# A change to a kernel

A Trainium2 kernel in raw Bass. Each change is traced through the code before it is run; then its result is given, and at the end why.

## The inputs

From the reference program:

~~~python
D_MODEL = 1024
BATCH = 1
SEQ = 256
DEPTH = 2
HEAD_DIM = 64
A_HEADS = 4
IDX_HEADS = 8
IDX_DIM = 64
DSA_TOPK_MAX = 256
DSA_IDX_SCALE = (IDX_HEADS ** -0.5) * (IDX_DIM ** -0.5)
B_HEADS = 4
MOBA_BLOCK = 256
MOBA_TOPK = 3
MOBA_Q_CHUNK = 64
C_HEADS = 8
Q_BLOCK = 128
D_FF = 2816
ROPE_THETA = 10000.0
RMS_EPS = 1e-6
A_WIDTH = A_HEADS * HEAD_DIM
B_WIDTH = B_HEADS * HEAD_DIM
C_WIDTH = C_HEADS * HEAD_DIM
MIX_WIDTH = A_WIDTH + B_WIDTH + C_WIDTH
IN_SIZES = (A_WIDTH, HEAD_DIM, HEAD_DIM, IDX_HEADS * IDX_DIM, IDX_DIM, IDX_HEADS,
            B_WIDTH, B_WIDTH, B_WIDTH,
            C_WIDTH, C_WIDTH, C_WIDTH, C_HEADS, C_WIDTH)
IN_WIDTH = sum(IN_SIZES)
CTX_LEN = 256
GRID_W = 64
N_EVEN = (DEPTH + 1) // 2
N_ODD = DEPTH // 2
EPS = 1e-6
ML_HEADS = 4
ML_DQK = 128
ML_DV = 128
ML_CHUNK = 64
ML_QK_W = ML_HEADS * ML_DQK
ML_W = ML_HEADS * ML_DV
ML_GATES = 4 * ML_HEADS
GLA_HEADS = 4
GLA_DK = 64
GLA_DV = 128
GLA_LR = 16
GLA_TAU = 16.0
GLA_CHUNK = 32
RW_HEAD = 64
def setup_inputs(seed=0):
    out = dict(first_inputs(seed))
    for name, value in second_inputs(seed + 1).items():
        if name != "x":
            out[name + "_2"] = value
    return out
def setup_inputs(seed=0):
    import zlib
    import numpy as np
    out = dict(_drawn_inputs(seed))
    spreads = {}
    factors = {'a_q_norm': 5.354,
     'a_k_norm': 4.771,
     'b_q_norm': 5.813,
     'b_k_norm': 6.247,
     'c_q_norm': 5.351,
     'c_k_norm': 4.983,
     'norm_g_2': 3.111,
     'ffn_conv_b_2': 8.0,
     'ev_conv_b_2': 200.0,
     'ev_gla_b_2': 5.902,
     'ev_head_g_2': 113.06,
     'rw_w1_2': 176.774,
     'rw_w2_2': 172.854,
     'rw_a0_2': 5.859,
     'rw_a1_2': 5.848,
     'rw_a2_2': 5.867,
     'rw_w0_2': 3.816}
    for name, (base, spread) in spreads.items():
        noise = np.random.default_rng([zlib.crc32(name.encode()), seed]).standard_normal(out[name].shape)
        drawn = base * np.exp(spread * noise) if base else spread * noise
        out[name] = jnp.asarray(drawn.astype(out[name].dtype))
    for name, factor in factors.items():
        out[name] = (out[name] * factor).astype(out[name].dtype)
    return out
~~~

## The kernel

This version passes the check below. Parts that the changes do not touch are left out, as marked.

~~~python
from contextlib import ExitStack
from collections import namedtuple
import numpy as np
import concourse.bass as bass
from concourse import mybir
F32 = mybir.dt.float32
F32R = mybir.dt.float32r
ALU = mybir.AluOpType
ACT = mybir.ActivationFunctionType
AX = mybir.AxisListType
E05 = float(np.exp(np.float64(-0.5)))
WS = 2048
# ... lines 13 to 23 left out
        for n, key in enumerate(keys):
# ... lines 25 to 42 left out
        self.eng, self.step, self.steps, self.before = eng, step, 0, None
# ... lines 44 to 54 left out
class Vector(Line):
    def tt(self, o, a, b, op, then=None):
        self.turn()
        self.done(self.eng.tensor_tensor(o, a, b, op), then)
    def tsc(self, o, a, s1, s2, op0, op1, then=None):
        self.turn()
        if op1 is None:
            self.done(self.eng.tensor_scalar(o, a, s1, None, op0), then)
        else:
            self.done(self.eng.tensor_scalar(o, a, s1, s2, op0, op1), then)
    def stt(self, o, a, s, b, op0, op1, then=None):
        self.turn()
        self.done(self.eng.scalar_tensor_tensor(out=o, in0=a, scalar=s, in1=b, op0=op0, op1=op1), then)
    def copy(self, o, i, then=None):
        self.turn()
        self.done(self.eng.tensor_copy(o, i), then)
    def red(self, o, i, op, then=None):
        self.turn()
        self.done(self.eng.tensor_reduce(o, i, AX.X, op), then)
    def peak(self, o, i, then=None):
        self.turn()
        self.done(self.eng.tensor_reduce(o, i, AX.X, ALU.max, negate=True), then)
    def recip(self, o, i, then=None):
        self.turn()
        self.done(self.eng.reciprocal(o, i), then)
    def fill(self, o, v, then=None):
        self.turn()
        self.done(self.eng.memset(o, v), then)
    def top8(self, o, i, then=None):
        self.turn()
        self.done(self.eng.max(o, i), then)
    def drop8(self, o, m8, i, v, then=None):
        self.turn()
        self.done(self.eng.match_replace(o, m8, i, v), then)
    def scan(self, o, a, b, init, op0, op1, then=None):
        self.turn()
        self.done(self.eng.tensor_tensor_scan(o, a, b, init, op0, op1), then)
class Scalar(Line):
    def act(self, o, i, f, then=None, bias=0.0, scale=1.0, total=None):
        self.turn()
        if total is None:
            self.done(self.eng.activation(o, i, f, bias=bias, scale=scale), then)
        else:
            self.done(self.eng.activation(o, i, f, bias=bias, scale=scale, accum_out=total), then)
    def copy(self, o, i, then=None, scale=1.0):
        self.turn()
        self.done(self.eng.activation(o, i, ACT.Copy, scale=scale), then)
class Pool(Line):
    def tt(self, o, a, b, op, then=None):
        self.turn()
        self.done(self.eng.tensor_tensor(o, a, b, op), then)
class Tensor:
    def __init__(self, eng):
        self.eng, self.taken = eng, [()] * 8
    def bank(self, b, *taken_by):
# ... lines 110 to 115 stand in the diff
            ins.then_inc(*then.of.next(then.key))
    def tr(self, o, i, ident, then=None):
        ins = self.eng.transpose(o, i, ident[0:i.shape[0], 0:i.shape[0]])
        if then is not None:
            ins.then_inc(*then.of.next(then.key))
def bc(ap, n):
    return ap.unsqueeze(2).to_broadcast([ap.shape[0], ap.shape[1], n])
def bm(ap, n):
    return ap.unsqueeze(1).to_broadcast([ap.shape[0], n, ap.shape[1]])
# ... lines 125 to 127 left out
def tile_plan(dr):
# ... lines 129 to 131 left out
    def ffn_tiles(i, gu, dn, mod=None):
        for f in range(22):
            plan.append((("gu", i, f), gu[f], WS))
            n, part = mod_parts(f)
            if mod is not None and part < 2:
                mod_tile(mod, 2 * n + part)
# ... lines 138 to 189 left out
    return key[0] in SPLIT and not (key[0:2] == ("gu", 5) and key[2] % 2)
def split_runs(keys):
    runs = [[]]
    for key in keys:
        if key[0] in SPLIT:
# ... lines 195 to 198 left out
def program(nc, dr, out):
    ctx = ExitStack()
    with ctx:
        def sb(name, shape):
            return ctx.enter_context(nc.sbuf_tensor(name, shape, F32))
        def sem(name):
            return ctx.enter_context(nc.semaphore(name))
# ... lines 206 to 210 left out
        psum = ctx.enter_context(nc.psum_tensor("psum", [128, 8, 512], F32))
        def bank(i):
            return psum[:, i, :]
# ... lines 214 to 224 left out
        def at(name, shape, where, dt=F32):
# ... lines 226 to 255 left out
        runs = split_runs([key for key, _, _ in plan])
# ... lines 257 to 265 left out
        for key, _, _ in plan:
# ... lines 267 to 306 left out
        def mms(T, specs, then=None):
            for n, (o, l, r, a, z) in enumerate(specs):
                T.mm(o, l, r, a, z, then if n == len(specs) - 1 else None)
        def trs(T, specs, then=None):
# ... lines 311 to 316 left out
        LATE = (("m", 0), ("f", 1), ("f", 2), ("m", 1), ("f", 3))
# ... lines 318 to 333 left out
        def src_of(q):
# ... lines 335 to 341 left out
            part, w = (1 if q[0] == "c" else 0), q[-1]
# ... lines 343 to 360 left out
        XMAT = [wide[:, 4096 * (1 + i):4096 * (2 + i)] for i in range(2)]
        XT = wide[:, 25856:29952].rearrange("p (k t) -> p k t", k=8)
        x_whole = wide[:, 8192:10240].rearrange("p (k t) -> p k t", k=8)
        ntmp = sb("ntmp", [128, 256])
# ... lines 365 to 389 left out
        def norm_squares(A, q, n, ts=range(2)):
            src = src_of(q)[0]
            sm = nsmall(q)
            for t in ts:
                A.eng.wait_ge(*rows_ready(q, n, t))
                A.act(scratch_of(q)[1], src[:, t, 512 * n:512 * n + 512], ACT.Square, sq_ok(q) if n and t else None,
                      scale=1.0 / 32, total=sm[:, 2 * n + t:2 * n + t + 1])
# ... lines 397 to 403 left out
        def rows_act(A, q, ks):
            scale = src_of(q)[1]
# ... lines 406 to 408 left out
        def rows_dve(D, q, ks):
            scale = src_of(q)[1]
# ... lines 411 to 451 left out
        def row_high(A, q, k):
            src, scale, shift, c0, cols = src_of(q)
# ... lines 454 to 462 left out
        def row_low(D, q, k):
            src, scale, shift, c0, cols = src_of(q)
# ... lines 465 to 477 left out
        def norm_act(A, q):
# ... lines 479 to 481 left out
            src, scale, shift, c0, cols = src_of(q)
# ... lines 483 to 516 left out
        def norm_dve(D, q):
# ... lines 518 to 520 left out
            src, scale, shift, c0, cols = src_of(q)
# ... lines 522 to 535 left out
        def norm_pe(T, q, ks=range(8)):
# ... lines 537 to 575 left out
        def half_products(T, k, cols, b, wt, o, then=None):
# ... lines 577 to 580 left out
        def conv_entry_pe(T):
            tiles = [("gu", 4, f) for f in range(2)]
            def chunk(k, cols):
                for f, key in enumerate(tiles):
                    for half in range(2):
                        b = 2 * f + half
                        if k == 0 and cols == CTX:
                            T.eng.wait_ge(*w_lo[key])
                            T.bank(b, prod_ok[4, f] if half else gate_free(4, f))
                        then = None
                        if k == 7 and cols == LAT:
                            then = w_free(key) if half else gate_mm((4, f))
                        half_products(T, k, cols, b, (high(key), low(key)), 1024 * half + 128 * k, then)
                    if k == 7 and cols == LAT:
                        mod_pe(T, 1, 4, f)
# ... lines 596 to 671 left out
        def ffn_pe(T, i):
# ... lines 673 to 675 left out
            late = norms[0] in LATE
# ... lines 677 to 712 left out
            for f in range(2 if late or i == 4 else 0, 22):
                gate_up(f, range(8))
                if i == 4:
                    n, part = mod_parts(f)
# ... lines 717 to 884 left out
        def conv_taps(D, i, f):
            l, lat0 = i - 4, 256 if i == 4 else 0
            g, a = IMG[:, f % 2, :, :], ACC[:, f % 3, :]
            al = a[:, lat0:lat0 + 256].rearrange("p (r c) -> p r c", r=4)
# ... lines 889 to 1008 left out
        TWO = range(2)
# ... lines 1010 to 1019 left out
        sums = arena[:, 18208:18240].rearrange("p (b h) -> p b h", b=2)
# ... lines 1021 to 1032 left out
        HEADS = ([("a", i, 4 + i // 2, i % 2, 19, V0) for i in range(4)]
# ... lines 1034 to 1073 left out
        def mod_pe(T, l, n, g):
            place, spad, _ = spare_of(l, n)
# ... lines 1076 to 1085 left out
        def mod_turn_pe(T, l, n):
            _, _, mrow = spare_of(l, n)
# ... lines 1088 to 1103 left out
        def mod_vectors(D, l, n):
            place, spad, _ = spare_of(l, n)
# ... lines 1106 to 1116 left out
        def mixer_pe(T, l):
            te = T.eng
            x_hi, x_lo = xh(256), xl(256)
            behind = behind_pe(T, l)
# ... lines 1121 to 1224 left out
        def scores_pe(T, l, it):
# ... lines 1226 to 1234 left out
            for a, hd in enumerate(heads):
                _, _, qi, half, ki, _ = HEADS[hd]
# ... lines 1237 to 1273 left out
        def mixer_act(A, l):
# ... lines 1275 to 1277 left out
            behind = behind_act(A, l)
# ... lines 1279 to 1401 left out
        def mixer_dve(D, l):
# ... lines 1403 to 1406 left out
            behind = behind_dve(D, l)
# ... lines 1408 to 1567 left out
        def gate_squares(A, q, n, js=range(2)):
# ... lines 1569 to 1587 left out
        def gate_mult(D, q, n, js=TWO):
# ... lines 1589 to 1599 left out
        def gate_add(D, q, n, js=range(2)):
# ... lines 1601 to 1687 left out
        KIND = ("ek", "eb", 4, 3, 2, 0, 1)
# ... lines 1689 to 1735 left out
        def ev_entry_pe(T):
            def chunk(c, k, cols):
                key = ("evf", c // 2)
                if k == 0 and cols == CTX:
                    if c % 2 == 0:
                        T.eng.wait_ge(*w_lo[key])
                    T.bank(c, ef_d[c])
                then = None
                if k == 7 and cols == LAT:
                    then = w_free(key) if c % 2 else ef_mm(c // 2)
                half_products(T, k, cols, c, (high(key), low(key)), 256 * k + 128 * (c % 2), then)
# ... lines 1747 to 1868 left out
        def mlstm_values(T, p):
            hd, z, _ = stage_of(p)
# ... lines 1871 to 1881 left out
        def mlstm_pe(T):
# ... lines 1883 to 1908 left out
            for j, ph in STEPS:
                if ph == 0:
                    hd, z, _ = stage_of(j)
# ... lines 1912 to 1924 left out
        def gates_turned(T, z, what):
# ... lines 1926 to 1930 left out
            else:
                b = 6 if z else 5
                T.bank(b, row_a[z])
                te.wait_ge(*row_d[z, "bm"])
# ... lines 1935 to 1996 left out
        def mlstm_dve(D):
# ... lines 1998 to 2017 left out
            for j, ph in STEPS:
                if ph == 0:
                    ve.wait_ge(*ml_mm["bm", j])
# ... lines 2021 to 2045 left out
        def mlstm_factors(D, p):
            hd, z, _ = stage_of(p)
# ... lines 2048 to 2057 left out
        def mlstm_out(D, p):
            hd, z, _ = stage_of(p)
# ... lines 2060 to 2160 left out
        def scores(T, i):
            te = T.eng
            z, hp, kind, u = item(i)
            late, early = (0, 1) if z else (1, 0)
# ... lines 2165 to 2249 left out
        def decayed(D, i):
# ... lines 2251 to 2253 left out
            late, early = (0, 1) if z else (1, 0)
            ex, qt, kt = GEX[i % 2], GQT[i % 2], GKT[i % 2]
            ve.wait_ge(*gl_a["ex", i])
            if i > 1:
                last = KIND[(i - 2) % 7]
                ve.wait_ge(*gl_mm[("kbt", (i - 2) // 7) if last == "ek" else ("kbt", (i - 3) // 7) if last == "eb"
# ... lines 2260 to 2347 left out
        def ev_act(A):
            se = A.eng
            norm_act(A, ("e", 0))
            for c in range(13):
                se.wait_ge(*ef_done(c))
                p = bank(c % 4)
                if c < 8:
                    A.act(q4[:, c, :, :], p.rearrange("p (s t) -> p s t", s=2), ACT.Identity, ef_a(c),
                          scale=cw[:, 1, c:c + 1], bias=P("cb")[:, c:c + 1])
# ... lines 2357 to 2413 left out
        def ev_dve(D):
# ... lines 2415 to 2418 left out
            for c in range(13):
# ... lines 2420 to 2425 left out
                for n, part in mod_behind(c):
                    if part == 2:
# ... lines 2428 to 2450 left out
            for i in LOGS:
                x, a, b = log_parts(i)
                ve.wait_ge(*lsn_a[i])
                D.stt(x, x, 0.0, a, ALU.min, ALU.subtract, lsn_ok(i))
# ... lines 2455 to 2483 left out
        BV = XMAT[0][:, 0:2048].rearrange("p (k t) -> p k t", k=8)
        YZ = XMAT[0][:, 2048:4096].rearrange("p (c k v) -> p c k v", c=4, k=8)
        VZ = XMAT[1].rearrange("p (c k v) -> p c k v", c=8, k=8)
# ... lines 2487 to 2494 left out
        PC = small[:, 96:112]
        bones = C("bones")
        tri2 = C("tri2").rearrange("p (z j) -> p z j", z=2)
        near = C("near").rearrange("p (y j) -> p y j", y=3)
        ms, mi = [C(n).rearrange("p (z j) -> p z j", z=2) for n in ("ms", "mi")]
# ... lines 2500 to 2506 stand in the diff
        def unit(n):
            for x in spare:
                if x[1] + 256 * n <= x[0].shape[1]:
                    x[1] += 256 * n
                    return x[0][:, x[1] - 256 * n:x[1]]
            raise ValueError("no room")
        def blocks(n=1):
# ... lines 2514 to 2522 stand in the diff
        BESIDE_KEYS = {1: 1, 3: 5}
        ITEMS = [(tb, g) for tb in FOUR for g in TWO]
        mix_ok = signal("mix_ok", [(4, k) for k in range(8)] + list(MIXES[1:]))
# ... lines 2526 to 2541 left out
        def chunk(n):
            return n if n < 8 else (3, 2, 1, 0, 7, 6, 5, 4)[n - 8]
        def late(n):
            return chunk(n) >= 4
# ... lines 2546 to 2567 stand in the diff
        sc_mm = [signal(f"sc_mm{g}", scan_keys(mm_names)) for g in TWO]
        sc_a = [signal(f"sc_a{g}", scan_keys(act_names)) for g in TWO]
        sc_d = [signal(f"sc_d{g}", scan_keys(dve_names)) for g in TWO]
        sc_p = [signal(f"sc_p{g}", [(n, x) for n in range(16) for x in ("br", "mj1", "mj2", "mj3")]) for g in TWO]
        on_ok, onr_ok, onn_ok = [signal(n, TWO) for n in ("on_ok", "onr_ok", "onn_ok")]
        yt2_mm, rg_mm, yg_ok = [signal(n, range(8)) for n in ("yt2_mm", "rg_mm", "yg_ok")]
        yc_ok = signal("yc_ok", range(8))
# ... lines 2575 to 2590 stand in the diff
            te.wait_ge(*landed(key))
            w = raw(key)
            s = slice(64 * z, 64 * z + 64)
# ... lines 2594 to 2600 left out
        def decay_pe(T, z):
            for i, (tb, n) in enumerate(ITEMS):
                decay_item_pe(T, z, tb, n, i)
        def decay_act(A, z):
            for i, (tb, n) in enumerate(ITEMS):
                decay_item_act(A, z, tb, n, i)
        def scan_pe(T, g):
# ... lines 2608 to 2637 stand in the diff
                    z, c = n // 8, chunk(n)
                    te.wait_ge(*lw_ok[z, 3, 1])
                    take((n, "cum"))
                    r = slice(64 * (c % 2), 64 * (c % 2) + 64)
                    o = single(g, (n, "cum"))
                    for a in FOUR:
                        for i in TWO:
                            f = 512 * g + 128 * a + 64 * i
                            T.mm(o[64 * i:64 * i + 64, a, :], LW[r, c // 2, f:f + 64], tri2[r, z, 0:64], True, True,
                                 mm((n, "cum")) if a == 3 and i else None)
                if old:
# ... lines 2649 to 2655 stand in the diff
                if old:
                    te.wait_ge(*a_[m, "w"])
                    te.wait_ge(*d_[m, "q3"])
                    one((m, "t1"), (td, ww))
                yield
                if new:
                    te.wait_ge(*d_[n, "ak"])
                    pair((n, "lta"), (al, ka), (ka, al))
                if old:
                    te.wait_ge(*a_[m, "t1"])
                    te.wait_ge(*p_[m, "mj3"])
                    one((m, "t2"), (mj4, us))
# ... lines 2668 to 2720 stand in the diff
            w = raw(("rg2",))
            b = 4 * g + k % 2
            T.bank(b, yc_ok[k])
            T.eng.wait_ge(*onn_ok[g])
            for c in FOUR:
                for i in TWO:
                    p = slice(64 * i, 64 * i + 64)
                    T.mm(bank(b)[p, 64 * c:64 * c + 64], YZ[p, c, k, :], eye[p, :], True, True,
# ... lines 2729 to 2740 left out
        def outputs_act(A, g):
            yield from scan_act(A, g)
            for _ in FOUR:
                yield
        def outputs_dve(D, g):
            yield from scan_dve(D, g)
            for k in range(4 * g, 4 * g + 4):
                y = KK[:, k, 0:256]
                D.eng.wait_ge(*yt2_mm[k])
                D.stt(y, bank(4 * g + k % 2)[:, 0:256], lx[:, 0, k:k + 1], BV[:, k, :], ALU.mult, ALU.add, yc_ok(k))
# ... lines 2751 to 2753 left out
        def scan_act(A, g):
            se = A.eng
            e1, e2, lt, ww, us = [x[g] for x in (SE1, SE2, SLT, SWW, SUS)]
            uu, tq = SUT[g][:, 0], SUT[g][:, 1]
            mm, a_, d_, p_ = sc_mm[g], sc_a[g], sc_d[g], sc_p[g]
# ... lines 2759 to 2777 stand in the diff
                yield
                if old:
                    take(us, (m, "t1"), -1.0)
                yield
                if new:
# ... lines 2783 to 2796 stand in the diff
                yield
                if n == 16:
# ... lines 2799 to 2802 left out
                    yield
                    yield
# ... lines 2805 to 2818 stand in the diff
            hs = slice(4 * g, 4 * g + 4)
            mm, a_, d_, p_ = sc_mm[g], sc_a[g], sc_d[g], sc_p[g]
            for n in ROUNDS:
                new, m = n < 16, n - 1
                yield
                if new:
# ... lines 2825 to 2831 stand in the diff
                             p_((n, "br")))
                yield
                yield
                if new:
                    ge.wait_ge(*a_[n, "lta"])
                    G.tt(SMJ[g], SLT[g], bm(joins[:, z, 0, :], 4), ALU.mult, p_((n, "mj1")))
# ... lines 2838 to 2841 left out
                if new:
                    ge.wait_ge(*mm[n, "m2"])
                    G.tt(SMJ[g], SLT[g], bm(joins[:, z, 1, :], 4), ALU.mult, p_((n, "mj2")))
                    if n:
                        ge.wait_ge(*mm[m, "t2"])
                    G.tt(SM4[g], SLT[g], bm(joins[:, z, 2, :], 4), ALU.mult, p_((n, "mj3")))
# ... lines 2848 to 2850 left out
        def over(x):
            return x.unsqueeze(2).to_broadcast([128, 2, 4, 64])
# ... lines 2853 to 2862 stand in the diff
                new, old, m = n < 16, n > 0, n - 1
# ... lines 2864 to 2922 stand in the diff
                    yield
                    yield
                    ve.wait_ge(*onr_ok[g])
                    for c in FOUR:
                        y = YZ[:, c, hs, :]
                        D.tt(y, y, bc(NR[:, c, hs], 64), ALU.mult, onn_ok(g) if c == 3 else None)
# ... lines 2929 to 2948 stand in the diff
                next(one)
            both(one, other)
# ... lines 2951 to 2966 left out
        def feature(T, i, k, x, cols, taken):
# ... lines 2968 to 2970 left out
            T.bank(k % 4, taken)
# ... lines 2972 to 2975 left out
        def head_sums(T, k):
# ... lines 2977 to 2980 left out
            T.mm(bank(6)[0:16, :], hs[:, 14 - 2 * k:30 - 2 * k], SQUARES[k % 6], k == 0, k == 7, rw_mm(("kk", k)))
        def rwkv_pe(T):
# ... lines 2983 to 3005 left out
            for k in range(8):
# ... lines 3007 to 3009 left out
                for j in (2 * k - 8, 2 * k - 7) if k > 3 else ():
                    T.bank(4 + j % 4, n4_ok[j])
                    for a in TWO:
                        T.mm(bank(4 + j % 4)[64 * a:64 * a + 64, :], ident[0:16, 2 * j + a:2 * j + a + 1].to_broadcast([16, 64]),
# ... lines 3014 to 3019 left out
            for i, (tb, g) in enumerate(ITEMS):
# ... lines 3021 to 3061 left out
        def rwkv_act(A):
# ... lines 3063 to 3076 left out
            for k in range(8):
                se.wait_ge(*tile_done(1, k))
                A.act(KK[:, k, :], bank(k % 4), ACT.Identity, scale=kv[:, 0, k:k + 1])
                if k > 5:
                    se.wait_ge(*rw_mm["kk", k - 6])
                A.act(SQUARES[k % 6], bank(k % 4), ACT.Square, rw_act(("kk", k)), scale=kv[:, 0, k:k + 1])
# ... lines 3083 to 3094 left out
            for i, (tb, g) in enumerate(ITEMS):
# ... lines 3096 to 3106 left out
        def low_act(A, i):
# ... lines 3108 to 3111 left out
            elif i == 5:
                A.act(GS, bank(b)[:, 0:256], ACT.Sigmoid, rw_act(("low", i)))
            else:
# ... lines 3115 to 3123 stand in the diff
                D.stt(to[:, k, :], XX[:, k, lo:512], mu[:, i, k:k + 1], XT[:, k, lo:512], ALU.mult, ALU.add,
                      mix_ok(i) if k == 7 else None)
        def receptance_block(D, k):
# ... lines 3127 to 3132 left out
        def rwkv_dve(D):
            ve = D.eng
            gates_end(D, GATES[2], GATES[3], RAW)
            D.tsc(okv, kv[:, 1, :], -1.0, 1.0, ALU.mult, ALU.add)
            for q, n in enumerate((1, -1, 1, -1)):
                a, b = max(n, 0), 256 + min(n, 0)
                ve.wait_ge(*xh_ok[RAW[0], 2 * q + 1])
                D.tt(XX[:, 2 * q:2 * q + 2, a:b], XT[:, 2 * q:2 * q + 2, a - n:b - n], XT[:, 2 * q:2 * q + 2, a:b], ALU.subtract)
                e = 0 if n > 0 else 255
                D.tsc(XX[:, 2 * q:2 * q + 2, e:e + 1], XT[:, 2 * q:2 * q + 2, e:e + 1], -1.0, None, ALU.mult, None)
            for c in FOUR:
# ... lines 3144 to 3147 left out
                D.tt(d[:, :, a:b], s[:, :, a - n:b - n], s[:, :, a:b], ALU.subtract)
                D.tsc(d[:, :, e:e + 1], s[:, :, e:e + 1], -1.0, None, ALU.mult, None)
                D.stt(XM[0][:, c, :], XX[:, c, :], mu[:, 4, c:c + 1], XT[:, c, :], ALU.mult, ALU.add, mix_ok((4, c)))
            for q, n in ((2, 64), (3, -64)):
                ve.wait_ge(*xh_ok[RAW[1], 2 * q + 1])
                a, b = 256 + max(n, 0), 512 + min(n, 0)
                D.tt(XX[:, 2 * q:2 * q + 2, a:b], XT[:, 2 * q:2 * q + 2, a - n:b - n], XT[:, 2 * q:2 * q + 2, a:b], ALU.subtract)
                e = 256 if n > 0 else 448
                D.tsc(XX[:, 2 * q:2 * q + 2, e:e + 64], XT[:, 2 * q:2 * q + 2, e:e + 64], -1.0, None, ALU.mult, None)
                for k in (2 * q, 2 * q + 1):
                    D.stt(XM[0][:, k, :], XX[:, k, :], mu[:, 4, k:k + 1], XT[:, k, :], ALU.mult, ALU.add, mix_ok((4, k)))
# ... lines 3159 to 3161 left out
            for k in range(8):
                ve.wait_ge(*rw_act["kk", k])
                D.tsc(K[:, k, :], AK[:, k, :], kv[:, 1, k:k + 1], okv[:, k:k + 1], ALU.mult, ALU.add)
# ... lines 3165 to 3171 left out
            D.tsc(ROOTS, ROOTS, 1e-12, None, ALU.max, None)
# ... lines 3173 to 3187 left out
            for k in range(8):
                D.stt(BV[:, k, :], R[:, k, :], kv[:, 2, k:k + 1], K[:, k, 256:512], ALU.mult, ALU.mult, rw_dve(("rk", k)))
# ... lines 3190 to 3213 left out
        def _(eng):
# ... lines 3215 to 3229 left out
        def _(eng):
# ... lines 3231 to 3244 left out
        def _(eng):
# ... lines 3246 to 3264 left out
        def _(eng):
# ... lines 3266 to 3278 left out
        def _(eng):
# ... lines 3280 to 3315 left out
    off, at = {}, 0
# ... lines 3317 to 3334 left out
    at = 0
# ... lines 3336 to 3348 left out
    at, pos = 0, {}
# ... lines 3350 to 3467 left out
    at, s = 0, {}
# ... lines 3469 to 3487 left out
~~~

## The check

Each version is built for the chip and then run in the instruction-level simulator with its race detector on. The run must end, and the outputs must be finite and agree with the reference within bounds. A version can fail by a data race, a semaphore race, a deadlock, NaN or inf, wrong values, a read of memory that it has not written, or a refusal by the build. The simulator fills memory that was never written with NaN and refuses most reads of bytes that still belong to an earlier tile.

## Change 1, to the kernel above

~~~diff
--- before.py
+++ after.py
@@ -110,6 +110,10 @@
         for tick in self.taken[b]:
             self.eng.wait_ge(*tick)
         self.taken[b] = taken_by
+    def pair(self, b, tick):
+        for t in self.taken[b] + tuple(t for t in self.taken[b + 1] if t not in self.taken[b]):
+            self.eng.wait_ge(*t)
+        self.taken[b] = self.taken[b + 1] = (tick,)
     def mm(self, o, l, r, a, z, then=None):
         ins = self.eng.matmul(o, l, r, start=a, stop=z)
         if then is not None:
@@ -2500,7 +2504,7 @@
         joins = C("joins").rearrange("p (z m j) -> p z m j", z=2, m=3)
         eye = C("eye")
         hs = C("hs")
-        PAIR = eye.unsqueeze(1).unsqueeze(1).to_broadcast([128, 2, 4, 64])
+        EYES = eye.unsqueeze(1).to_broadcast([128, 4, 64])
         lx = P("lnx").rearrange("p (i k) -> p i k", i=2)
         LEAD = 5
         spare = [[x, 0] for x in [wide[:, 25344:33024]] + [ring[:, i, :] for i in range(3)]]
@@ -2514,9 +2518,10 @@
             if n == 1:
                 return unit(1).rearrange("p (k t) -> p k t", k=4)
             return unit(2).rearrange("p (y k t) -> p y k t", y=2, k=4)
-        STFT, SIT, SUT, SATB, SRAB, SKA, SRH = [[blocks(2) for _ in TWO] for _ in range(7)]
+        SUT = [unit(3).rearrange("p (y k t) -> p y k t", y=3, k=4) for _ in TWO]
+        STFT, SATB, SRAB, SKA, SRH = [[blocks(2) for _ in TWO] for _ in range(5)]
         SE1 = [unit(2)[:, 0:264].rearrange("p (k t) -> p k t", k=4) for _ in TWO]
-        SAL, SBE, SE2, SLT, SMJ, SM4, STD, SMT, SWW, SUS = [[blocks() for _ in TWO] for _ in range(10)]
+        SAL, SBE, SE2, SLT, SMJ, SM4, STD, SMT, SWW, SUS, SIT = [[blocks() for _ in TWO] for _ in range(11)]
         ST = unit(2).rearrange("p (k v) -> p k v", k=8)
         MIXES = (4, 2, 1, 5, 0, 3)
         LOW = {4: ("ra1", 64, 0), 1: ("rw1", 128, 4), 5: ("rg1", 128, 5)}
@@ -2546,22 +2551,22 @@
         def feeds(n):
             return n % 8 < 7
         def mm_names(n):
-            new, m = n < 16, n - 1
-            return ([(n, "cum")] * new + [(m, "w"), (m, "t1")] * (n > 0) + [(n, "lta")] * new + [(m, "t2")] * (n > 0)
-                    + [(n, "n2")] * new + [(m, "us")] * (n > 0) + [(n, "n3"), (n, "n4")] * new
-                    + [(m, "s")] * (n > 0 and feeds(m)) + [(m, "y")] * (n > 0 and late(m))
-                    + [(n, x) for x in ("p", "f0", "m2", "q2", "mt", "m3")] * new
-                    + [(n, "fab")] * (new and feeds(n)) + [(n, "q3")] * new + [(n, "rab")] * (new and late(n)))
+            new, m, z = n < 16, n - 1, n == 16
+            return ([(n, "cum")] * new + [(m, "wv")] * (n > 0 and m % 8 > 0) + [(m, "w"), (m, "t1")] * (n > 0) + [(n, "lta")] * new
+                    + [(m, "t2")] * (n > 0) + [(n, "n2")] * new + [(m, "us")] * (n > 0) + [(m, "yv"), (m, "y")] * z + [(n, "n4"), (n, "n3"), (n, "p")] * new
+                    + [(m, "yv"), (m, "y")] * (n > 0 and late(m) and new) + [(n, "m2")] * new + [(m, "s")] * (n > 0 and feeds(m))
+                    + [(n, "q2v"), (n, "q2")] * new + [(n, "rab")] * (new and late(n)) + [(n, x) for x in ("m3", "mt", "q3")] * new
+                    + [(n, "fab")] * (new and feeds(n)))
         def act_names(n):
             new, m = n < 16, n - 1
             return ([(n, "e1"), (n, "e2")] * new + [(m, "w"), (m, "t1")] * (n > 0) + [(n, "lta")] * new
-                    + [(m, "t2")] * (n > 0) + [(n, x) for x in ("n2", "n4", "f0", "m2", "m3")] * new
+                    + [(m, "t2")] * (n > 0) + [(n, x) for x in ("n2", "n4", "m2", "m3")] * new
                     + [(n, "fab")] * (new and feeds(n)))
         def dve_names(n):
-            new, m = n < 16, n - 1
-            return ([(n, "ak"), (n, "pc"), (n, "tft"), (n, "it")] * new + [(m, "us")] * (n > 0) + [(n, "n3")] * new
-                    + [(m, "s")] * (n > 0 and feeds(m)) + [(m, "y")] * (n > 0 and late(m))
-                    + [(n, x) for x in ("p", "q2", "mt", "q3")] * new + [(n, "rab")] * (new and late(n)))
+            new, m, z = n < 16, n - 1, n == 16
+            return ([(n, "ak"), (n, "tft"), (n, "it")] * new + [(m, "us")] * (n > 0) + [(m, "y")] * z + [(n, "n3"), (n, "p")] * new
+                    + [(m, "y")] * (n > 0 and late(m) and new) + [(m, "s")] * (n > 0 and feeds(m)) + [(n, "q2")] * new
+                    + [(n, "rab")] * (new and late(n)) + [(n, x) for x in ("mt", "q3")] * new)
         ROUNDS = range(17)
         def scan_keys(names):
             return [key for n in ROUNDS for key in names(n)]
@@ -2575,16 +2580,18 @@
         NM, NV, NR = [x.rearrange("p (c k) -> p c k", c=4) for x in (small[:, 0:32], small[:, 32:64], small[:, 112:144])]
         wo_mm = signal("wo_mm", TWO)
         wo_a, wo_d = [signal(n, TWO) for n in ("wo_a", "wo_d")]
-        BY_ACT = {"cum": "e2", "w": "w", "t1": "t1", "t2": "t2", "lta": "lta", "n2": "n2", "n4": "n4", "f0": "f0", "m2": "m2",
+        BY_ACT = {"cum": "e2", "w": "w", "t1": "t1", "t2": "t2", "lta": "lta", "n2": "n2", "n4": "n4", "m2": "m2",
                   "m3": "m3", "fab": "fab"}
-        order_of = scan_keys(mm_names)
-        bank_no = [{key: 4 * g + n % 4 for n, key in enumerate(order_of)} for g in TWO]
-        def scan_bank(g, key):
-            return bank(bank_no[g][key])
-        def single(g, key):
-            return scan_bank(g, key)[:, 0:256].rearrange("p (k t) -> p k t", k=4)
+        SECOND = ("w", "lta", "n2", "n3", "p", "m2", "q2", "m3", "q3")
+        def first_bank(g, key):
+            return 4 * g + 2 * (key[1] in SECOND)
+        def blocks_of(g, key):
+            b = first_bank(g, key)
+            return psum[:, b:b + 2, :].rearrange("p b n -> p (b n)").rearrange("p (k y t) -> p y k t", k=4, y=4)
+        def single(g, key, y=0):
+            return blocks_of(g, key)[:, y]
         def double(g, key):
-            return scan_bank(g, key).rearrange("p (y k t) -> p y k t", y=2, k=4)
+            return blocks_of(g, key)[:, 0:2]
         def decay_item_pe(T, z, tb, n, b):
             te = T.eng
             key = ("rw2", z)
@@ -2608,30 +2615,48 @@
             te = T.eng
             al, be, mj, mj4, td, mt, ww, us = [x[g] for x in (SAL, SBE, SMJ, SM4, STD, SMT, SWW, SUS)]
             tt_, tf = STFT[g][:, 0], STFT[g][:, 1]
-            itt = SIT[g][:, 0]
-            uu, tq = SUT[g][:, 0], SUT[g][:, 1]
+            it1 = SIT[g]
+            uu, tq, itt = [SUT[g][:, y] for y in range(3)]
             mm, a_, d_, p_ = sc_mm[g], sc_a[g], sc_d[g], sc_p[g]
             def take(key):
-                T.bank(bank_no[g][key], a_[key[0], BY_ACT[key[1]]] if key[1] in BY_ACT else d_[key])
-            def quarters(o, terms, then=None):
+                T.pair(first_bank(g, key), a_[key[0], BY_ACT[key[1]]] if key[1] in BY_ACT else d_[key])
+            def head(o, l, r, a, i, j, begin, end, then=None):
+                p, q = slice(64 * i, 64 * i + 64), slice(64 * j, 64 * j + 64)
+                T.mm(o[q, a, :], l[p, a, :], r[p, a, :] if len(r.shape) == 3 else r[p, :], begin, end, then)
+            def cross(o, terms, then=None, open_=False):
+                for k, (l, r) in enumerate(terms):
+                    for a in TWO:
+                        end = k == len(terms) - 1 and a == 1 and not open_
+                        for b in (a, a + 2):
+                            for i in TWO:
+                                last = k == len(terms) - 1 and b == 3 and i
+                                head(o, l, r, b, i, 1 - i if b > 1 else i, k == 0 and a == 0, end, then if last else None)
+            def straight(o, l, r, begin, then=None, behind=None):
                 for a in FOUR:
-                    for k, (l, r) in enumerate(terms):
-                        for i in TWO:
-                            p = slice(64 * i, 64 * i + 64)
-                            T.mm(o[p, a, :], l[p, a, :], r[p, a, :] if len(r.shape) == 3 else r[p, :], k == 0,
-                                 k == len(terms) - 1, then if a == 3 and k == len(terms) - 1 and i else None)
+                    if a == 2 and behind:
+                        te.wait_ge(*mm[behind])
+                    for i in TWO:
+                        head(o, l, r, a, i, i, begin and a % 2 == 0, a % 2 == 1, then if a == 3 and i else None)
             def one(key, *terms):
                 take(key)
-                quarters(single(g, key), terms, mm(key))
+                cross(single(g, key), terms, mm(key))
+            def one_straight(key, l, r):
+                take(key)
+                straight(single(g, key), l, r, True, mm(key))
+            def with_state(key, terms, l):
+                take(key)
+                part = (key[0], key[1] + "v")
+                cross(single(g, key), terms, mm(part), True)
+                straight(single(g, key), l, ST[:, 4 * g:4 * g + 4, :], False, mm(key), part)
             def pair(key, first, second):
                 take(key)
-                quarters(double(g, key)[:, 0], [first])
-                quarters(double(g, key)[:, 1], [second], mm(key))
+                cross(single(g, key), [first])
+                cross(single(g, key, 1), [second], mm(key))
             for n in ROUNDS:
                 new, old, m = n < 16, n > 0, n - 1
                 ka, rh = SKA[g][:, n % 2], SRH[g][:, n % 2]
                 values = VZ[:, chunk(m), 4 * g:4 * g + 4, :] if old else None
-                state = ST[:, 4 * g:4 * g + 4, :]
+                outputs = [(SRAB[g][:, 1], values), (SRAB[g][:, 0], us)]
                 if n == 8 and g == 0:
                     decay_pe(T, 1)
                 if new:
@@ -2649,7 +2674,7 @@
                     te.wait_ge(*d_[m, "mt"])
                     if m % 8:
                         te.wait_ge(*d_[m - 1, "s"])
-                        one((m, "w"), (mt, values), (SKA[g][:, m % 2], state))
+                        with_state((m, "w"), [(mt, values)], SKA[g][:, m % 2])
                     else:
                         one((m, "w"), (mt, values))
                 yield
@@ -2668,53 +2693,61 @@
                 yield
                 if new:
                     te.wait_ge(*d_[n, "tft"])
-                    pair((n, "n2"), (tt_, tf), (tf, tt_))
+                    take((n, "n2"))
+                    cross(single(g, (n, "n2")), [(tt_, tf)])
+                    cross(single(g, (n, "n2"), 1), [(tf, tt_)])
+                    te.wait_ge(*d_[n, "it"])
+                    cross(single(g, (n, "n2"), 2), [(it1, eye)], mm((n, "n2")))
                 if old:
                     te.wait_ge(*a_[m, "t2"])
                     one((m, "us"), (td, ww))
                 yield
-                if new:
-                    te.wait_ge(*d_[n, "it"])
-                    te.wait_ge(*a_[n, "n2"])
-                    one((n, "n3"), (itt, uu))
-                    one((n, "n4"), (uu, tq))
-                if old:
+                if n == 16:
                     te.wait_ge(*d_[m, "us"])
-                    if feeds(m):
-                        te.wait_ge(*a_[m, "fab"])
-                        one((m, "s"), (SATB[g][:, 1], values), (SATB[g][:, 0], us))
-                    if late(m):
-                        te.wait_ge(*d_[m, "rab"])
-                        one((m, "y"), (SRAB[g][:, 1], values), (SRH[g][:, m % 2], state), (SRAB[g][:, 0], us))
-                yield
-                if n == 16:
-                    for _ in range(5):
+                    te.wait_ge(*d_[m, "rab"])
+                    with_state((m, "y"), outputs, SRH[g][:, m % 2])
+                    for _ in range(6):
                         yield
                     return
+                te.wait_ge(*a_[n, "n2"])
+                one((n, "n4"), (uu, tq))
+                one((n, "n3"), (itt, uu))
+                yield
                 te.wait_ge(*a_[n, "n4"])
                 te.wait_ge(*d_[n, "n3"])
-                one((n, "p"), (tq, SIT[g][:, 1]))
+                one_straight((n, "p"), tq, it1)
+                if old and late(m):
+                    te.wait_ge(*d_[m, "us"])
+                    te.wait_ge(*d_[m, "rab"])
+                    with_state((m, "y"), outputs, SRH[g][:, m % 2])
                 yield
                 te.wait_ge(*d_[n, "p"])
-                one((n, "f0"), (tf, eye))
                 te.wait_ge(*p_[n, "mj1"])
-                one((n, "m2"), (mj, tf))
+                take((n, "m2"))
+                cross(single(g, (n, "m2"), 1), [(tf, eye)])
+                cross(single(g, (n, "m2")), [(mj, tf)], mm((n, "m2")))
+                if old and feeds(m):
+                    te.wait_ge(*d_[m, "us"])
+                    te.wait_ge(*a_[m, "fab"])
+                    one((m, "s"), (SATB[g][:, 1], values), (SATB[g][:, 0], us))
                 yield
                 te.wait_ge(*a_[n, "m2"])
-                pair((n, "q2"), (uu, tt_), (tt_, uu))
+                take((n, "q2"))
+                cross(single(g, (n, "q2"), 1), [(tt_, uu)], mm((n, "q2v")))
+                straight(single(g, (n, "q2")), uu, tt_, True, mm((n, "q2")), (n, "q2v"))
                 te.wait_ge(*p_[n, "br"])
-                one((n, "mt"), (be, ka))
+                if late(n):
+                    pair((n, "rab"), (al, rh), (be, rh))
                 yield
                 te.wait_ge(*d_[n, "q2"])
                 te.wait_ge(*p_[n, "mj2"])
                 one((n, "m3"), (mj, tf))
+                one((n, "mt"), (be, ka))
+                yield
+                te.wait_ge(*a_[n, "m3"])
+                one_straight((n, "q3"), uu, tt_)
                 if feeds(n):
                     pair((n, "fab"), (al, eye), (be, eye))
-                yield
-                te.wait_ge(*a_[n, "m3"])
-                one((n, "q3"), (uu, tt_))
-                if late(n):
-                    pair((n, "rab"), (al, rh), (be, rh))
                 yield
         def turned_pe(T, k):
             g = k // 4
@@ -2759,19 +2792,21 @@
             def take(o, key, scale=1.0):
                 se.wait_ge(*mm[key])
                 A.copy(o, single(g, key), a_(key), scale=scale)
-            def take_both(o, key):
-                se.wait_ge(*mm[key])
-                A.copy(o, double(g, key), a_(key))
             for n in ROUNDS:
                 new, old, m = n < 16, n > 0, n - 1
                 if n == 8 and g == 0:
                     decay_act(A, 1)
                 if new:
+                    z = n // 8
+                    pc = PC[:, 8 * (n % 2) + 4 * g:8 * (n % 2) + 4 * g + 4]
                     se.wait_ge(*mm[n, "cum"])
                     if old:
-                        se.wait_ge(*d_[m, "pc"])
+                        se.wait_ge(*d_[m, "ak"])
                         se.wait_ge(*p_[m, "br"])
                     A.act(e1[:, :, 1:65], single(g, (n, "cum")), ACT.Exp, a_((n, "e1")))
+                    if n > 1 and feeds(m - 1):
+                        se.wait_ge(*d_[m - 1, "s"])
+                    A.act(pc, single(g, (n, "cum"))[:, :, 0 if z else 63], ACT.Exp)
                     A.act(e2, single(g, (n, "cum")), ACT.Exp, a_((n, "e2")), scale=-1.0)
                 if old:
                     take(ww, (m, "w"))
@@ -2783,14 +2818,15 @@
                     se.wait_ge(*d_[n, "tft"])
                     if old:
                         se.wait_ge(*p_[m, "mj3"])
-                    A.copy(lt, double(g, (n, "lta"))[:, 0], a_((n, "lta")))
+                    A.copy(lt, single(g, (n, "lta")), a_((n, "lta")))
                 if old:
                     take(ww, (m, "t2"), -1.0)
                 if n == 16 and g == 0:
                     A.act(small[:, 216:217], ident[:, 0:1], ACT.Sqrt)
                 yield
                 if new:
-                    take_both(SUT[g], (n, "n2"))
+                    se.wait_ge(*mm[n, "n2"])
+                    A.copy(SUT[g], blocks_of(g, (n, "n2"))[:, 0:3], a_((n, "n2")))
                 yield
                 if new:
                     take(tq, (n, "n4"))
@@ -2805,14 +2841,16 @@
                     yield
                     return
                 yield
-                take(STFT[g][:, 0], (n, "f0"))
-                take(uu, (n, "m2"), -1.0)
+                se.wait_ge(*mm[n, "m2"])
+                A.copy(STFT[g][:, 0], single(g, (n, "m2"), 1))
+                A.copy(uu, single(g, (n, "m2")), a_((n, "m2")), scale=-1.0)
                 yield
                 yield
                 take(uu, (n, "m3"), -1.0)
+                yield
                 if feeds(n):
-                    take_both(SATB[g], (n, "fab"))
-                yield
+                    se.wait_ge(*mm[n, "fab"])
+                    A.copy(SATB[g], double(g, (n, "fab")), a_((n, "fab")))
                 yield
         def scan_pool(G, g):
             ge = G.eng
@@ -2825,7 +2863,7 @@
                     z, c = n // 8, chunk(n)
                     ge.wait_ge(*a_[n, "e2"])
                     if n:
-                        ge.wait_ge(*mm[m, "rab" if late(m) else "q3"])
+                        ge.wait_ge(*mm[m, "fab" if feeds(m) else "q3"])
                     G.tt(SBE[g], K[:, hs, 64 * c:64 * c + 64], SE2[g], ALU.mult, None if late(n) else p_((n, "br")))
                     if late(n):
                         G.tt(SRH[g][:, n % 2], R[:, hs, 64 * c - 256:64 * c - 192], SE1[g][:, :, 1:65], ALU.mult,
@@ -2853,10 +2891,24 @@
         def scan_dve(D, g):
             ve = D.eng
             e1, e2 = SE1[g], SE2[g]
-            tft, it = STFT[g], SIT[g]
+            tft, it1 = STFT[g], SIT[g]
             hs = slice(4 * g, 4 * g + 4)
             s4 = ST[:, hs, :]
             mm, a_, d_, p_ = sc_mm[g], sc_a[g], sc_d[g], sc_p[g]
+            def outputs(m):
+                ve.wait_ge(*mm[m, "y"])
+                y = YZ[:, chunk(m) - 4, hs, :]
+                if m < 8:
+                    D.copy(y, single(g, (m, "y")), d_((m, "y")))
+                else:
+                    D.tt(y, y, single(g, (m, "y")), ALU.add, d_((m, "y")))
+            def moments(m):
+                c = chunk(m) - 4
+                y, s, a = YZ[:, c, hs, :], ntmp[:, :].rearrange("p (k v) -> p k v", k=4), NM[:, c, hs]
+                D.red(a, y, ALU.add)
+                D.stt(y, bc(a, 64), -1.0 / 64, y, ALU.mult, ALU.add)
+                D.tt(s, y, y, ALU.mult)
+                D.red(NV[:, c, hs], s, ALU.add)
             for edge in (0, 65):
                 D.fill(e1[:, :, edge:edge + 1], 1.0)
             for n in ROUNDS:
@@ -2864,59 +2916,25 @@
                 if new:
                     z, c = n // 8, chunk(n)
                     tok = slice(64 * c, 64 * c + 64)
-                    pc = PC[:, 8 * (n % 2) + 4 * g:8 * (n % 2) + 4 * g + 4]
                 yield
                 if new:
                     ve.wait_ge(*a_[n, "e2"])
                     D.tt(SAL[g], AK[:, hs, tok], e2, ALU.mult)
                     D.tt(SKA[g][:, n % 2], KK[:, hs, tok], e1[:, :, 2 * z:2 * z + 64], ALU.mult, d_((n, "ak")))
-                    D.copy(pc, e1[:, :, 1 if z else 64], d_((n, "pc")))
                 yield
                 if new:
                     ve.wait_ge(*mm[n, "lta"])
                     D.tt(tft, double(g, (n, "lta")), over(near[:, z:z + 2, :]), ALU.mult, d_((n, "tft")))
-                    D.tt(it, PAIR, tft, ALU.subtract, d_((n, "it")))
+                    D.tt(it1, EYES, tft[:, 1], ALU.subtract, d_((n, "it")))
                 yield
                 if old:
                     ve.wait_ge(*mm[m, "us"])
                     D.tt(SUS[g], SUS[g], single(g, (m, "us")), ALU.add, d_((m, "us")))
                 yield
-                if new:
-                    ve.wait_ge(*mm[n, "n3"])
-                    D.tt(it[:, 1], it[:, 1], single(g, (n, "n3")), ALU.add, d_((n, "n3")))
-                if old and feeds(m):
-                    ve.wait_ge(*mm[m, "s"])
-                    po = bc(PC[:, 8 * (m % 2) + 4 * g:8 * (m % 2) + 4 * g + 4], 64)
-                    if m % 8 == 0:
-                        if late(m):
-                            ve.wait_ge(*mm[m, "y"])
-                        D.tt(s4, single(g, (m, "s")), po, ALU.mult, d_((m, "s")))
-                    else:
-                        if late(m):
-                            ve.wait_ge(*mm[m, "y"])
-                        D.tt(s4, s4, single(g, (m, "s")), ALU.add)
-                        D.tt(s4, s4, po, ALU.mult, d_((m, "s")))
-                if old and late(m):
-                    ve.wait_ge(*mm[m, "y"])
-                    y = YZ[:, chunk(m) - 4, hs, :]
-                    if m < 8:
-                        D.copy(y, single(g, (m, "y")), d_((m, "y")))
-                    else:
-                        D.tt(y, y, single(g, (m, "y")), ALU.add, d_((m, "y")))
-                yield
-                if new:
-                    ve.wait_ge(*mm[n, "p"])
-                    D.tt(tft[:, 1], it[:, 1], single(g, (n, "p")), ALU.add, d_((n, "p")))
-                if m >= 12:
-                    c = chunk(m) - 4
-                    y, s, a = YZ[:, c, hs, :], ntmp[:, :].rearrange("p (k v) -> p k v", k=4), NM[:, c, hs]
-                    D.red(a, y, ALU.add)
-                    D.stt(y, bc(a, 64), -1.0 / 64, y, ALU.mult, ALU.add)
-                    D.tt(s, y, y, ALU.mult)
-                    D.red(NV[:, c, hs], s, ALU.add)
-                elif old and m < 8 and g == 0:
-                    D.tsc(BV[:, m, :], BV[:, m, :], lx[:, 1, m:m + 1], None, ALU.add, None)
                 if n == 16:
+                    outputs(m)
+                    yield
+                    moments(m)
                     D.tsc(NV[:, :, hs], NV[:, :, hs], 1.0 / 64, 64e-5, ALU.mult, ALU.add)
                     D.recip(NR[:, :, hs], NV[:, :, hs], on_ok(g))
                     yield
@@ -2929,20 +2947,41 @@
                     yield
                     yield
                     return
-                yield
+                ve.wait_ge(*mm[n, "n3"])
+                D.tt(it1, it1, single(g, (n, "n3")), ALU.add, d_((n, "n3")))
+                yield
+                ve.wait_ge(*mm[n, "p"])
+                D.tt(tft[:, 1], it1, single(g, (n, "p")), ALU.add, d_((n, "p")))
+                if old and late(m):
+                    outputs(m)
+                elif old and m < 8 and g == 0:
+                    D.tsc(BV[:, m, :], BV[:, m, :], lx[:, 1, m:m + 1], None, ALU.add, None)
+                yield
+                if old and feeds(m):
+                    ve.wait_ge(*mm[m, "s"])
+                    po = bc(PC[:, 8 * (m % 2) + 4 * g:8 * (m % 2) + 4 * g + 4], 64)
+                    if m % 8:
+                        D.tt(s4, s4, single(g, (m, "s")), ALU.add)
+                        D.tt(s4, s4, po, ALU.mult, d_((m, "s")))
+                    else:
+                        D.tt(s4, single(g, (m, "s")), po, ALU.mult, d_((m, "s")))
                 yield
                 ve.wait_ge(*mm[n, "q2"])
                 D.tt(tft, tft, double(g, (n, "q2")), ALU.add, d_((n, "q2")))
-                ve.wait_ge(*mm[n, "mt"])
-                D.tt(SMT[g], single(g, (n, "mt")), bm(ms[:, z, :], 4), ALU.mult, d_((n, "mt")))
-                yield
-                yield
-                ve.wait_ge(*mm[n, "q3"])
-                D.tt(STD[g], tft[:, 0], single(g, (n, "q3")), ALU.add, d_((n, "q3")))
                 if late(n):
                     ve.wait_ge(*mm[n, "rab"])
                     D.tt(SRAB[g], double(g, (n, "rab")), mi[:, z, :].unsqueeze(1).unsqueeze(1).to_broadcast([128, 2, 4, 64]),
                          ALU.mult, d_((n, "rab")))
+                yield
+                ve.wait_ge(*mm[n, "mt"])
+                D.tt(SMT[g], single(g, (n, "mt")), bm(ms[:, z, :], 4), ALU.mult, d_((n, "mt")))
+                if m >= 12:
+                    moments(m)
+                elif old and late(m) and m < 8 and g == 0:
+                    D.tsc(BV[:, m, :], BV[:, m, :], lx[:, 1, m:m + 1], None, ALU.add, None)
+                yield
+                ve.wait_ge(*mm[n, "q3"])
+                D.tt(STD[g], tft[:, 0], single(g, (n, "q3")), ALU.add, d_((n, "q3")))
                 yield
         def lead(one, other):
             for _ in range(LEAD):
@@ -3115,9 +3154,11 @@
                 A.copy(TA[0:64, :], bank(b)[0:64, :], rw_act(("low", i)))
         def value_rows(line, i, cc, then):
             tb, g = ITEMS[i]
-            p4 = bank(i % 2).rearrange("p (k d) -> p k d", k=4)
-            for a in TWO:
-                line.copy(VZ[64 * a:64 * a + 64, 2 * tb + cc, 4 * g:4 * g + 4, :], p4[64 * cc:64 * cc + 64, :, 64 * a:64 * a + 64],
+            flat = psum[64 * cc:64 * cc + 64, :, :].rearrange("p b n -> p (b n)")
+            b = 512 * (i % 2)
+            for a, x in ((0, flat[:, b:b + 640]), (1, flat[:, b + 64:b + 448])):
+                x = x.rearrange("p (q u t) -> p q u t", q=2, t=64)[:, :, 0:3:2, :]
+                line.copy(VZ[64 * a:64 * a + 64, 2 * tb + cc, 4 * g:4 * g + 4, :].rearrange("p (q k) v -> p q k v", q=2), x,
                           then if a else None)
         def mix(D, i, to, lo=0):
             for k in range(8):
~~~

### Trace

1. Hunks in order.
- `Tensor.pair`: waits for the ticks of two PSUM banks and sets one tick on both.
- `EYES` replaces `PAIR`. `SUT` gets three blocks (`unit(3)`), `SIT` one.
- `mm_names`, `act_names`, `dve_names`: keys `wv`, `yv`, `q2v` added, `f0` and `pc` gone, order changed.
- `single`/`double` now address bank pairs, 256 columns per head.
- `scan_pe`: `cross`, `straight`, `with_state`, new stage order.
- `scan_act`: writes `PC`, copies three blocks at `n2`, `fab` one stage later.
- `scan_pool`: waits for `fab` or `q3`.
- `scan_dve`: `outputs`, `moments`, new order.
- `value_rows`: swaps halves of heads 2 and 3 in `VZ`.

2. Space. `wide[:, 25344:33024]` holds 30 units; each ring slot of `WS = 2048` holds 8, so 54 in all. New demand is 6 + 20 + 4 + 22 + 2 = 54; the old was 28 + 4 + 20 + 2 = 54. First fit puts `SUT`, the ten doubles and both `SE1` into `wide` (6 + 20 + 4 = 30). The 22 singles and `ST` fill the rings as 8, 8, 6 + 2. It fits exactly. `SE1[0]` now lies at 32000:32512, where `SRH[1]` lay, and is filled earlier than that was. The earlier owner of those columns is in left-out lines.

3. Key order on PE. Trip n=0: cum, lta, n2, n4, n3, p, m2, q2v, q2, m3, mt, q3, fab. The list gives the same. Trip n=6, m=5: cum, wv, w, t1, lta, t2, n2, us, n4, n3, p, yv, y, m2, s, q2v, q2, rab, m3, mt, q3, fab; equal. At n=16, m=15: wv, w, t1, t2, us, yv, y; equal, and `feeds(15)` is false, so no s. DVE gives ak, tft, it, us, n3, p, y, s, q2, rab, mt, q3; ACT gives e1, e2, w, t1, lta, t2, n2, n4, m2, m3, fab. Both match their lists.

4. Are halves consistent? Call N the natural halves and S the ones with heads 2 and 3 exchanged. `1 - i if b > 1 else i` makes `cross` turn N into S and S into N.
- lta from N `al`, `ka`: S, so `tft`, `it1`, `SLT`, `mj`, `mj4` are S.
- n2: N for `uu`, `tq`, `itt`. n4 and n3 from N: S. `it1` plus n3 is S with S. `tq` is now S, and `one_straight((n, "p"), tq, it1)` stays S.
- m2: `tf` by `eye` gives `tt_` in N, and `(mj, tf)` gives `uu` in N.
- q2: `cross` `(tt_, uu)` is S and is added to `tf` (S); `straight` is N and is added to `tt_` (N).
- m3: N. q3 straight: N, so `td` is N.
- mt, fab, rab: S.
- w: S `mt` by `values`, which must be S, gives N; the state term is straight N.
- t1: S. t2 from S `mj4`, `us`: N. us: S with S `SUS`.
- s and y from S operands: N, matching `ST`, `PC` and `YZ`.

5. Is `values` S? For a=0, `(q u t)` over 640 columns has q stride 320: offsets 0, 128, 320, 448. Heads 2 and 3 come from their second halves. For a=1, base 64 with q stride 192: 64, 192, 256, 384. That is S. The last column is 511, so the read stays in one bank. Any other reader of `VZ` would be in left-out lines.

6. Algebra. `itt` was `I - tt_`; now it is `it1` transposed through `eye`, and `it1 = EYES - tf`, with `tf` the transpose of `tt_` as the old pair used them. Same value. `PC` was a copy of `e1` at 64 or 1; `e1[:, :, 1:65]` is exp of the product, so columns 63 or 0 are right.

7. Written bits. Heads 0 and 1 lie in the first bank of a pair, 2 and 3 in the second. `begin` is set at a=0, which covers heads 0 and 2, once for each half. The Trainium skill's PSUM page says start clears the bits of the whole bank in the written quadrants and keeps the data, so head 1 then overwrites and later terms add. A second `cross` at y=1 clears bits of y=0, which is already complete. In `with_state` the straight part passes begin false and adds. At q2 both parts are complete products. The sums are right.

8. Do different row tiles write one bank together? The same page says that this collides. Heads 0 and 1 use row half i to column half i in both forms. Heads 2 and 3 differ, and `if a == 2 and behind: te.wait_ge(*mm[behind])` waits for the last cross matmul. The TensorE page has matmuls completing in order, so that tick covers all. For p and q3, `take` waits for the previous consumer.

9. Bank ticks. Pair 4g+2: w, lta, n2, n3, p, m2, q2, m3, q3 in turn, each `take` waiting for the former's reader. lta has two readers, but ACT waits for `d_[n, "tft"]` before its own. Pair 4g: cum, t1, t2, us, n4, y, s, rab, mt, fab; the reader of each is the tick. ACT and DVE never read one live pair together.

10. `fab` now follows q3 and reads `al` and `be`. Can DVE overwrite `SAL` early? It waits for `a_[n, "e2"]`, which ACT issues after its wait for `fab` of m and after cum of n. Pool waits for `mm[m, "fab" if feeds(m) else "q3"]`, past mt and rab. `SRH[n % 2]` was last read by y of n-2, earlier still. Closed.

11. `PC` on ACT: slot n%2 was read by s of n-2; `if n > 1 and feeds(m - 1)` waits for it. At n=9, s of 7 does not exist and s of 5 was waited for at n=7. DVE reads after `e2`. e1 reuse waits for `ak` and `br`; `pc` is no longer a reader.

12. Other reuse. `uu` is rewritten after m2, beyond n3 and n4. `tq` is rewritten after n4 while n3 reads only `itt`, `uu`. `STFT[:, 0]` is written by ACT after m2, which followed `d_[n, "p"]`. `it1` changes after n3, beyond n2. `ST` changes after mm s, beyond y on PE. `SRAB` changes after mm rab, beyond y of m; `SUS` after t1, beyond s.

13. Deadlock. PE stages 0 to 9 are cum/w, t1, lta/t2, n2/us, n4/n3, p/y, m2/s, q2/rab, m3/mt, q3/fab. The printed ACT and DVE readers fall in the same stages, and each round has ten yields; n=16 has 4 + 6 on PE. `decay_pe(T, 1)` at n=8 waits for `landed(key)` and, on its eight banks, for readers issued at earlier stages of both groups. No cycle is seen.

14. Tail. `outputs` runs at n=16, then `moments(15)`; moments of 12 to 14 run at rounds 13 to 15. The `BV` bias is added for m=0..3 in one branch and 4..7 in the other, once each. `turned_pe` then waits on whatever ticks remain.

15. Operands. The n2 copy is partition plus three dimensions; DVE takes one PSUM input per instruction. Row half 0 to column half 64 is a legal tile, and cum already mixes row and column halves.

16. No fault was found. The riskiest new access is the straight state product into the bank that crossed heads 2 and 3 have just written; the wait on `mm[behind]` closes it. The remaining doubt lies in unseen readers of `VZ` and the earlier owner of the moved `SE1` columns. The forecast is a pass.

Verdict before the run: it passes the check (chance of passing: 83 in 100).

### Result

The version passed the check. It also gave the right result on a Trainium2 chip.

## Why change 1 passed

A near version failed with a data race:

~~~text
PsumBankConflict: PSUM bank conflict (core 0): PE WRITE(psum) and the earlier PE WRITE(psum) both use PSUM bank 3, partitions 0-31, and nothing orders them: the earlier instruction is PE instruction #10046 and engine PE is only synchronized with PE instructions through #10038. PSUM collision: two Tensor Engine matmuls from different row tiles (stationary operands at SBUF partitions 64 and 0, tiling mode 64x64) write the same PSUM bank quadrant (partitions 0-63 and 0-63) without ordering. The PE array runs different row tiles of one tiling mode concurrently; on trn2 this is NRT error 1004 (PSUM_COLLISION) at 4 or more fp32 columns per matmul and silently wrong sums at 1-2 columns.
[cut]
~~~

From that version to this one:

~~~diff
--- before.py
+++ after.py
@@ -2553,8 +2553,8 @@
         def mm_names(n):
             new, m, z = n < 16, n - 1, n == 16
-            return ([(n, "cum")] * new + [(m, "w"), (m, "t1")] * (n > 0) + [(n, "lta")] * new + [(m, "t2")] * (n > 0)
-                    + [(n, "n2")] * new + [(m, "us")] * (n > 0) + [(m, "y")] * z + [(n, "n4"), (n, "n3"), (n, "p")] * new
-                    + [(m, "y")] * (n > 0 and late(m) and new) + [(n, "m2")] * new + [(m, "s")] * (n > 0 and feeds(m))
-                    + [(n, "q2")] * new + [(n, "rab")] * (new and late(n)) + [(n, x) for x in ("m3", "mt", "q3")] * new
+            return ([(n, "cum")] * new + [(m, "wv")] * (n > 0 and m % 8 > 0) + [(m, "w"), (m, "t1")] * (n > 0) + [(n, "lta")] * new
+                    + [(m, "t2")] * (n > 0) + [(n, "n2")] * new + [(m, "us")] * (n > 0) + [(m, "yv"), (m, "y")] * z + [(n, "n4"), (n, "n3"), (n, "p")] * new
+                    + [(m, "yv"), (m, "y")] * (n > 0 and late(m) and new) + [(n, "m2")] * new + [(m, "s")] * (n > 0 and feeds(m))
+                    + [(n, "q2v"), (n, "q2")] * new + [(n, "rab")] * (new and late(n)) + [(n, x) for x in ("m3", "mt", "q3")] * new
                     + [(n, "fab")] * (new and feeds(n)))
         def act_names(n):
@@ -2630,8 +2630,10 @@
                         for b in (a, a + 2):
                             for i in TWO:
-                                last = end and b == 3 and i
+                                last = k == len(terms) - 1 and b == 3 and i
                                 head(o, l, r, b, i, 1 - i if b > 1 else i, k == 0 and a == 0, end, then if last else None)
-            def straight(o, l, r, begin, then=None):
+            def straight(o, l, r, begin, then=None, behind=None):
                 for a in FOUR:
+                    if a == 2 and behind:
+                        te.wait_ge(*mm[behind])
                     for i in TWO:
                         head(o, l, r, a, i, i, begin and a % 2 == 0, a % 2 == 1, then if a == 3 and i else None)
@@ -2644,6 +2646,7 @@
             def with_state(key, terms, l):
                 take(key)
-                cross(single(g, key), terms, open_=True)
-                straight(single(g, key), l, ST[:, 4 * g:4 * g + 4, :], False, mm(key))
+                part = (key[0], key[1] + "v")
+                cross(single(g, key), terms, mm(part), True)
+                straight(single(g, key), l, ST[:, 4 * g:4 * g + 4, :], False, mm(key), part)
             def pair(key, first, second):
                 take(key)
@@ -2731,6 +2734,6 @@
                 te.wait_ge(*a_[n, "m2"])
                 take((n, "q2"))
-                cross(single(g, (n, "q2"), 1), [(tt_, uu)])
-                straight(single(g, (n, "q2")), uu, tt_, True, mm((n, "q2")))
+                cross(single(g, (n, "q2"), 1), [(tt_, uu)], mm((n, "q2v")))
+                straight(single(g, (n, "q2")), uu, tt_, True, mm((n, "q2")), (n, "q2v"))
                 te.wait_ge(*p_[n, "br"])
                 if late(n):
~~~

The rule comes from the Trainium skill's PSUM page and the message: matmuls from different row tiles may not write one bank and quadrant at once. For heads 2 and 3, `cross` sends rows 64-127 to partitions 0-63 through `1 - i if b > 1 else i`, while `straight` sends rows 0-63 there. Both land in the second bank of the pair.

This version puts a completion tick on the last `cross` matmul, `mm(part)` or `mm((n, "q2v"))`. `straight` runs `te.wait_ge(*mm[behind])` at `a == 2`, before its first head in that bank. Heads 0 and 1 keep the same row tile in both forms, so they need no wait. The page's in-order matmul completion lets the last tick cover all.

The near version had neither tick nor wait. Its message names PE against PE, bank 3, stationary operands at partitions 64 and 0, with synchronization reaching only #10038 before #10046. For group 0, bank 3 is the second bank of the pair used by `w` and `q2`, so the pair is likely one of those; the message names no key. The same gap in `y` would fall in the second bank of the other pair (not run).

Elsewhere, `take` waits for the previous result's reader before the form changes.

The trace in hindsight. The forecast was right. Step 8 decided it: it found that the two forms use different row halves for heads 2 and 3 and closed this with `if a == 2 and behind: te.wait_ge(*mm[behind])`. The near version's bank 3 message confirms that risk. The unit total of 54, the ten stages and the `VZ` offsets 0, 128, 320, 448 recount correctly. Step 13's remark on `decay_pe(T, 1)` rested partly on left-out lines. The pass settles, for the simulator, the doubts about unseen `VZ` readers and the earlier owner of the moved `SE1` columns; the separate chip run gave the right result.

To carry over. When a change makes matmuls write a PSUM bank from the opposite row half, list the row tile of each write per bank and quadrant, and check for a completion wait wherever it changes, even between two terms of one accumulated result.
